# A change to a kernel

A Trainium2 kernel in raw Bass. Each change is traced through the code before it is run; then its result is given, and at the end why.

## The inputs

From the reference program:

~~~python
D_MODEL = 1024
BATCH = 1
SEQ = 512
DEPTH = 2
PLE_DIM = 256
FOX_HEADS = 8
FOX_HEAD_DIM = 64
FOX_WIDTH = FOX_HEADS * FOX_HEAD_DIM
HG_HEADS = 4
HG_KEY_DIM = 128
HG_VAL_DIM = 128
HG_WIDTH = HG_HEADS * HG_VAL_DIM
MIX_WIDTH = FOX_WIDTH + HG_WIDTH
IN_COLS = 3 * FOX_WIDTH + FOX_HEADS + 4 * HG_WIDTH
QUERY_BLOCK = 128
HG_CHUNK = 32
PEER_HEADS = 8
PEER_N_KEYS = 128
PEER_N_EXPERTS = PEER_N_KEYS * PEER_N_KEYS
PEER_QUERY_DIM = 256
PEER_HALF_DIM = PEER_QUERY_DIM // 2
PEER_TOPK = 16
PEER_TOKEN_BLOCK = 128
DEEPNORM_ALPHA = (2 * DEPTH) ** 0.25
DEEPNORM_BETA = (8 * DEPTH) ** -0.25
LN_EPS = 1e-5
RMS_EPS = 1e-6
MASK_VALUE = -1e30
LB_FLOOR = 1e-30
kernel_name = 'hybrid_fox_hgrn2_peer_deepnorm'
_drawn_inputs = setup_inputs
def setup_inputs(seed: int = 0) -> dict:
    key = jax.random.key(seed)
    ks = jax.random.split(key, 24)
    def nrm(k, shape, std):
        return std * jax.random.normal(k, shape, jnp.float32)
    beta = DEEPNORM_BETA
    col_scale = jnp.concatenate([
        jnp.ones((2 * FOX_WIDTH,), jnp.float32),
        jnp.full((FOX_WIDTH,), beta, jnp.float32),
        jnp.ones((FOX_HEADS + 2 * HG_WIDTH,), jnp.float32),
        jnp.full((HG_WIDTH,), beta, jnp.float32),
        jnp.ones((HG_WIDTH,), jnp.float32)])
    return {
        'x': nrm(ks[0], (BATCH, SEQ, D_MODEL), 1.0),
        'p': nrm(ks[1], (DEPTH, BATCH, SEQ, PLE_DIM), 1.0),
        'emb_ln_g': 1.0 + nrm(ks[2], (D_MODEL,), 0.02),
        'emb_ln_b': nrm(ks[3], (D_MODEL,), 0.02),
        'w_in': nrm(ks[4], (DEPTH, D_MODEL, IN_COLS), D_MODEL ** -0.5) * col_scale,
        'fox_fb': 1.0 + nrm(ks[5], (DEPTH, FOX_HEADS), 0.5),
        'fox_norm_g': 1.0 + nrm(ks[6], (DEPTH, FOX_WIDTH), 0.02),
        'hg_lb_logits': nrm(ks[7], (DEPTH, HG_HEADS * HG_KEY_DIM), 0.5),
        'hg_norm_g': 1.0 + nrm(ks[8], (DEPTH, HG_WIDTH), 0.02),
        'w_out': nrm(ks[9], (DEPTH, MIX_WIDTH, D_MODEL), beta * MIX_WIDTH ** -0.5),
        'ln1_g': 1.0 + nrm(ks[10], (DEPTH, D_MODEL), 0.02),
        'ln1_b': nrm(ks[11], (DEPTH, D_MODEL), 0.02),
        'peer_wq': nrm(ks[12], (DEPTH, D_MODEL, PEER_HEADS * PEER_QUERY_DIM), D_MODEL ** -0.5),
        'peer_keys': nrm(ks[13], (DEPTH, PEER_HEADS, 2, PEER_N_KEYS, PEER_HALF_DIM), PEER_HALF_DIM ** -0.5),
        'peer_u': nrm(ks[14], (DEPTH, PEER_N_EXPERTS, D_MODEL), D_MODEL ** -0.5),
        'peer_v': nrm(ks[15], (DEPTH, PEER_N_EXPERTS, D_MODEL), beta * PEER_HEADS ** -0.5),
        'ple_gate_w': nrm(ks[16], (DEPTH, D_MODEL, D_MODEL), D_MODEL ** -0.5),
        'ple_w': nrm(ks[17], (DEPTH, PLE_DIM, D_MODEL), beta * PLE_DIM ** -0.5),
        'ln2_g': 1.0 + nrm(ks[18], (DEPTH, D_MODEL), 0.02),
        'ln2_b': nrm(ks[19], (DEPTH, D_MODEL), 0.02),
    }
def setup_inputs(seed=0):
    import zlib
    import numpy as np
    out = dict(_drawn_inputs(seed))
    spreads = {}
    factors = {'fox_norm_g': 5.213, 'hg_norm_g': 7.826}
    for name, (base, spread) in spreads.items():
        noise = np.random.default_rng([zlib.crc32(name.encode()), seed]).standard_normal(out[name].shape)
        drawn = base * np.exp(spread * noise) if base else spread * noise
        out[name] = __import__('jax').numpy.asarray(drawn.astype(out[name].dtype))
    for name, factor in factors.items():
        out[name] = (out[name] * factor).astype(out[name].dtype)
    return out
~~~

## The kernel

This version passes the check below. Parts that the changes do not touch are left out, as marked.

~~~python
from contextlib import ExitStack
import concourse.bass as bass
from concourse import mybir
P = 128
T = 512
D = 1024
NT = T // P
NC = D // P
FH, FD = 8, 64
FW = FH * FD
HH, HD = 4, 128
HW = HH * HD
IN_COLS = 3 * FW + FH + 4 * HW
PH, NK, TOPK = 8, 128, 16
NE = NK * NK
SLOTS = PH * TOPK
PLE = 256
BANKS = 8
PANEL = 512
KC = NC // 2
RING = 4
GROUP = 4
UPANELS = NK // GROUP
CHUNK = 4
TB = P // 4
DT = T - P
BLOCKS = DT // TB
PAIR = 2
NG = DT // CHUNK
FIRST_CHUNK = 26
TURNS = {FIRST_CHUNK - 4: 1, FIRST_CHUNK + 28: 2, FIRST_CHUNK + 60: 3}
EARLY_DOTS = 2
# ... lines 33 to 39 stand in the diff
URING, VRING = 3, 4
ABANKS, GBANKS, IOTA_BANK = (4, 5, 0), (1, 2), 3
SIGMOID_BANKS = (0, 1, 2, 4, 5)
PLE_BANKS = (1, 2, 0, 5, 3, 6, 4, 7)
# ... lines 44 to 49 left out
CAND = sum(STAIR)
# ... lines 51 to 61 left out
    def __init__(self, sem, per_layer, before=0):
        self.sem, self.per_layer, self.before, self.made = sem, per_layer, before, 0
def build(nc, x, pT, emb_g, emb_b, w_in, fox_fb, fox_g, lbl, hg_g, w_out, ln1_g, ln1_b,
          wq, keysT, u, v, u_rows, v_rows, gate_w, ple_w, ln2_g, ln2_b, biases, consts, out):
    DEPTH = w_in.shape[0]
    ALPHA = (2 * DEPTH) ** 0.25
    SCALE = FD ** -0.5
    act_dram = nc.dram_tensor("act_scratch", (DEPTH, UPANELS, P, GROUP * DT), F32).ap()
    gate_dram = nc.dram_tensor("gate_scratch", (DEPTH, BLOCKS, P, NK, TB), F32).ap()
# ... lines 71 to 81 left out
    with ExitStack() as ctx:
        def sb(name, shape, dt=F32):
            return ctx.enter_context(nc.sbuf_tensor(name, shape, dt))
        names = []
        def sig(name, per_layer, before=0):
            s = Signal(ctx.enter_context(nc.semaphore(name)), per_layer, before)
            names.append((name, s))
            return s
        ps = ctx.enter_context(nc.psum_tensor("ps", [P, BANKS, 512], F32))
        h = sb("h", [P, NT, D])
        with ExitStack() as shared:
            hT_hi, hT_lo = (shared.enter_context(nc.sbuf_tensor(n, [P, NC, T], F32R)) for n in ("hT_hi", "hT_lo"))
        rows_mem = sb("rows_mem", [P, VBUF, D])
        panel = sb("panel", [P, 2, KC * PANEL])
        lng = sb("lng", [P, 2, D])
        ng = sb("ng", [P, 2, 512])
        pTs = sb("pTs", [P, 2, T])
        cst = sb("cst", [P, consts.shape[1]])
        cb = sb("cb", [P, 2 * P], BF16)
        def half(name, n):
            return shared.enter_context(nc.sbuf_tensor(name, [P, n], F32R))
        with ExitStack() as shared:
            u_hi, u_lo = (half(n, URING * D)[:].rearrange("p (b c n) -> p b c n", b=URING, c=NC)
                          for n in ("u_hi", "u_lo"))
        with ExitStack() as shared:
            half("below_w", 8192)
            w_hi, w_lo = (half(n, GROUP * DT)[:].rearrange("p (g t) -> p g t", g=GROUP) for n in ("w_hi", "w_lo"))
            half("below_v", 1024)
            v_hi, v_lo = (half(n, VRING * D)[:].rearrange("p (g d) -> p g d", g=VRING) for n in ("v_hi", "v_lo"))
        with ExitStack() as shared:
# ... lines 112 to 120 stand in the diff
        head_row = sb("head_row", [FD + LOW_ROW + FH, FH], F32R)
        ff_bias = sb("ff_bias", [FH, 1])
        stat = sb("stat", [P, NT, 12])
        mv = sb("mv", [P, NT, 2])
        rstd = sb("rstd", [P, NT])
        biases_s = sb("biases_s", [P, 1 + 2 * DEPTH, NC])
        ident = cst[:, 0:128]
# ... lines 128 to 131 left out
        zeros = reset[:, 0:1].to_broadcast([P, PANEL])
        ident_b, cmask_b = cb[:, 0:128], cb[:, 128:256]
        def part(at, *shape):
            n = 1
            for s in shape:
                n *= s
            ap = arena[:, at:at + n]
            if len(shape) == 2:
                return ap.rearrange("p (a b) -> p a b", b=shape[1])
            if len(shape) == 3:
                return ap.rearrange("p (a b c) -> p a b c", b=shape[1], c=shape[2])
            return ap
        fqT = part(0, 4, T)
        fkT = part(2048, 4, T)
        fv = part(4096, NT, FW)
        gt = [part(2048 * j, HH, T) for j in range(3)]
        hqT = part(7168, HH, T)
        kT = part(9216, HH, T)
        b = part(11264, HH, T)
        hi = part(13312, NT, HW)
        silu = part(15360, NT, HW)
        qe = part(17408, HH, T)
        kd = part(19456, HH, T)
        mix = part(21504, NT, D)
        pqT = part(0, 2 * PH, T)
        keys_s = part(9600, 2 * PH, NK)
        def scores(i):
            return part(16384 + i * 2048, 2 * PH * NK)
        gact = part(6144, GROUP, DT)
        tabT = part(7680, 3, DT)
# ... lines 162 to 169 stand in the diff
        wgt0 = part(12160, SLOTS)
        gmat = arena[:, 12288:20480].rearrange("p (b i t) -> p b i t", b=2, i=NK)
        def wact(q):
            return part((23552, 0, 3072, 20480)[q % WSLOTS] if q else 6144, GROUP, DT)
        def gin(q):
            return part((6144, 1536, 4608, 22016)[q % WSLOTS] if q else 20480, BLOCKS, GROUP, TB)
# ... lines 176 to 179 left out
        u_rows_in = [part(24576, D), lng[:, 0, :], lng[:, 1, :], ng[:].rearrange("p a d -> p (a d)"),
                     pTs[:].rearrange("p a t -> p (a t)")]
        v_rows_in = [rows_mem[:, k, :] for k in range(VBUF)]
        def zed_pieces(hd):
# ... lines 184 to 186 left out
            return [lng[:].rearrange("p a (l t) -> p (a l) t", t=T),
                    pTs[:], part(6144, 1, T)]
# ... lines 189 to 202 left out
        AT = rows_mem[:, 4, 0:4 * P].rearrange("p (a g n) -> p a g n", a=2, n=P)
# ... lines 204 to 215 left out
        iota_ps = ps[:, IOTA_BANK, 0:NK]
# ... lines 217 to 229 left out
        sel_u = sb("sel_u", [P, PH, TOPK], U32)
        sel_p = sb("sel_p", [P, PH, TOPK])
        expert = sb("expert", [P, SLOTS])
        table = sb("table", [P, 3, SLOTS])
        gate = table[:, 2, :].rearrange("p (h k) -> p h k", k=TOPK)
        gate_e = sb("gate_e", [P, PH, TOPK])
        gsum = sb("gsum", [P, 2, PH])
# ... lines 237 to 252 left out
        h_biased = sig("h_biased", 2 * NT)
        lb_shift = sig("lb_shift", 0, 1)
        lb_exp = sig("lb_exp", 0, 1)
# ... lines 256 to 262 stand in the diff
        hT_lo_ready = sig("hT_lo_ready", 3 * NC)
        ring_hi_ready = sig("ring_hi_ready", SPLITS)
        ring_lo_ready = sig("ring_lo_ready", SPLITS)
# ... lines 266 to 311 left out
        gate_sig = sig("gate_sig", 8)
# ... lines 313 to 321 left out
        table_ready = sig("table_ready", NT - 1)
        table_turned = sig("table_turned", NT - 1)
        tab_ready = sig("tab_ready", NT - 1)
# ... lines 325 to 327 left out
        gelu_done = sig("gelu_done", NK)
        u_hi_ready = sig("u_hi_ready", NK)
        u_lo_ready = sig("u_lo_ready", NK)
        act_out = [sig(f"act_out{r}", 16 * (UPANELS - 1)) for r in range(2)]
# ... lines 332 to 337 stand in the diff
        gate_in = [sig(f"gate_in{r}", 16 * len(range(r + 1, UPANELS, WSLOTS))) for r in range(WSLOTS)]
        last_gates = sig("last_gates", BLOCKS)
        w_first = sig("w_first", GROUP)
# ... lines 341 to 351 left out
        u_row_in = [sig(f"u_row_in{k}", 16 * len(range(k, SLOTS, UBUF))) for k in range(UBUF)]
        v_row_in = [sig(f"v_row_in{k}", 16 * len(range(k, SLOTS, VBUF))) for k in range(VBUF)]
        dotted = sig("dotted", SLOTS)
        gelu0_done = sig("gelu0_done", 1)
        wgt0_ready = sig("wgt0_ready", 1)
        rows_added = sig("rows_added", SLOTS)
# ... lines 358 to 364 left out
            def mark(self, ins, s, n=1):
                ins.then_inc(s.sem, n)
                s.made += n
                return s.made - self.layer * s.per_layer
            def link(self, ins, s):
                self.need(s, self.mark(ins, s))
        def product(pr, n):
            if n % 4 < 3:
                pr.need(products, n // 4 * 3 + n % 4 + 1)
            else:
# ... lines 375 to 383 stand in the diff
        G_PROJ = G_T1 + NC
        G_T2 = 0
        G_OUT = G_T2 + NC
        G_T3 = G_OUT + 8
        G_Q = G_T3 + NC
        Q_AT, S_AT = (0, 4, 12, 20), (8, 16, 24, 28)
        def bank(g):
            return ps[:, g % BANKS, :]
        def head_tile(s):
            return 2 * (s // (2 * NT)) + s % 2, s // 2 % NT
        def fox_s_bank(s):
            return ps[:, (0, 5)[s % 2], :]
        fox_t_bank, fox_o_bank = ps[:, 6, :], ps[:, 7, :]
        def level_bank(half):
            return ps[:, 1 + half, :]
        decay_bank, hg_o_bank = ps[:, 3, :], ps[:, 4, :]
        @block.sync
        def _(sp):
# ... lines 402 to 408 left out
            for layer in range(0, DEPTH):
# ... lines 410 to 455 left out
                for j in range(NK):
                    if j == 6 * TILE_SLOTS:
                        sp.wait_ge(dotted.sem, layer * dotted.per_layer + SLOTS)
# ... lines 459 to 467 left out
        def _(pe):
            pe.wait_ge(const_in.sem, 16)
            for layer in range(0, DEPTH):
# ... lines 471 to 478 left out
                def turn(src, g0, n, tiles_before=None):
                    o = [take(g0 + c, (hT_lo_ready, n * NC + c + 1)) for c in range(NC)]
                    for i in range(NT):
                        if tiles_before is not None:
                            pe.wait_ge(h_ready.sem, layer * h_ready.per_layer + h_ready.before + tiles_before + i + 1)
                        for c in range(NC):
                            mm = nc.tensor.transpose(o[c][:, i * P:(i + 1) * P], src[:, i, c * P:(c + 1) * P], ident)
                            if i == NT - 1:
                                pr.mark(mm, turned)
                def turned_in(n, c):
                    pe.wait_ge(hT_lo_ready.sem, layer * hT_lo_ready.per_layer + n * NC + c + 1)
# ... lines 490 to 495 left out
                def matmul3(o, lhs, rhs, start, stop):
                    for n, (a, b_) in enumerate(((1, 0), (0, 1), (0, 0))):
                        mm = nc.tensor.matmul(o, lhs[a], rhs[b_], start=(start and n == 0), stop=(stop and n == 2))
                    return mm
                def project(bank_for, by_token, after_turn=None, tiles_last=False):
                    o4 = []
                    for c in range(NC - RING if tiles_last else NC):
# ... lines 503 to 505 left out
                        for m in range(4):
                            if c == 0:
                                o4.append(bank_for(m))
                            if by_token:
                                mm = matmul3(o4[m], [x_[:, c, m * P:(m + 1) * P] for x_ in (hT_hi, hT_lo)], w,
                                             c == 0, c == NC - 1)
                            else:
                                mm = matmul3(o4[m], [x_[:, m * P:(m + 1) * P] for x_ in w],
# ... lines 514 to 519 left out
                    if tiles_last:
                        late = []
                        for m in range(4):
                            for c in range(NC - RING, NC):
# ... lines 524 to 526 left out
                                mm = matmul3(o4[m], [x_[:, c, m * P:(m + 1) * P] for x_ in (hT_hi, hT_lo)],
# ... lines 528 to 536 left out
                for part_ in range(2):
                    w = next_chunk()
                    for c in range(4):
                        turned_in(0, 4 * part_ + c)
                        mm = matmul3(o, [x_[:, c * P:(c + 1) * P] for x_ in w],
# ... lines 542 to 574 left out
                def fox_turn(s):
# ... lines 576 to 578 left out
                    for j in range(head_tile(s)[1] + 1):
                        mm = nc.tensor.transpose(fox_t_bank[:, j * P:(j + 1) * P], probs[:, s % 2, j * P:(j + 1) * P],
                                                 ident)
                    pr.mark(mm, probs_turned)
                def fox_values(s):
# ... lines 584 to 587 left out
                    for j in range(i + 1):
                        mm = nc.tensor.matmul(fox_o_bank[:, 0:FD], probsT[:, s % 2, j * P:(j + 1) * P],
                                              fv[:, j, hd * FD:(hd + 1) * FD], start=(j == 0), stop=(j == i))
                    pr.mark(mm, pv_done)
                def level_products(j):
                    hd, i = j // NT, j % NT
                    toks = slice(i * P, (i + 1) * P)
# ... lines 595 to 599 left out
                    for lev in range(MASKED):
                        kk, qq = (level(lev), level(lev)) if lev else (kT[:, hd, toks], hqT[:, hd, toks])
                        mm = nc.tensor.matmul(level_bank(lev // 3)[:, lev % 3 * P:(lev % 3 + 1) * P], kk, qq,
# ... lines 603 to 616 left out
                def hg_outputs(j):
# ... lines 618 to 627 left out
                    for g in range(2):
                        mm = nc.tensor.matmul(hg_o_bank[:, 0:HD], AT[:, j % 2, g, :], vv,
# ... lines 630 to 663 left out
                for g in range(8):
# ... lines 665 to 667 left out
                    for c in range(2):
                        mm = nc.tensor.matmul(ps[:, PLE_BANKS[g], :], pT_rows[:, c, i * P:(i + 1) * P],
# ... lines 670 to 682 left out
                def key_scores(k):
                    pe.wait_ge(pq_act.sem, layer * pq_act.per_layer + 2 * k + 2)
                    pe.wait_ge(pq_dve.sem, layer * pq_dve.per_layer + 2 * k + 2)
                    for i in range(NT):
                        o = take(G_Q + S_AT[k] + i, (score_sb, NT * k + i + 1))
                        for a in range(4):
                            mm = nc.tensor.matmul(o[:, a * NK:(a + 1) * NK],
                                                  pqT[:, 4 * k + a, i * P:(i + 1) * P],
                                                  keys_s[:, 4 * k + a, :], start=True, stop=True)
                        pr.mark(mm, key_scored)
# ... lines 693 to 702 left out
                def take5(g, release):
# ... lines 704 to 706 left out
                    freed.append(release)
                    return ps[:, SIGMOID_BANKS[g % 5], :]
                pe.wait_ge(score_sb.sem, layer * score_sb.per_layer + 4 * NT)
                for half in range(2):
                    project(lambda i: take5(4 * half + i, (gate_sig, 4 * half + i + 1)), True)
                for j in range(NK):
                    pe.wait_ge(u_lo_ready.sem, layer * u_lo_ready.per_layer + j + 1)
                    if j < 3:
                        pe.wait_ge(gate_sig.sem, layer * gate_sig.per_layer + 4 + j)
# ... lines 716 to 744 stand in the diff
                    return matmul3(bank(2 * i + half), [x_[:, j % GROUP, i * P:(i + 1) * P] for x_ in (w_hi, w_lo)],
                                   [x_[:, j % VRING, half * 512:(half + 1) * 512] for x_ in (v_hi, v_lo)],
                                   j == 0, j == NK - 1)
                for j in range(NK - GROUP):
                    need_v_lo(pr, j)
                    pe.wait_ge(w_lo_ready.sem, layer * w_lo_ready.per_layer + j + 1)
                    for k in range(6):
                        i, half = k // 2, k % 2
                        if j == 0 and k in ABANKS:
                            pe.wait_ge(gelu_done.sem, layer * gelu_done.per_layer
                                       + max(u for u in range(NK) if ABANKS[u % 3] == k) + 1)
                        mm = second(j, i, half)
                    pr.mark(mm, y_done)
                for i in range(3):
                    for j in range(NK - GROUP, NK):
# ... lines 760 to 762 left out
                        for half in range(2):
                            mm = second(j, i, half)
                        if i == 2:
                            pr.mark(mm, y_done)
                    if i < 2:
                        pr.mark(mm, y_tile)
        @block.scalar
        def _(act):
            for i in range(NT):
# ... lines 772 to 774 left out
                nc.scalar.activation(h[:, i, :], h[:, i, :], ACT.Copy, scale=rstd[:, i:i + 1]).then_inc(h_ready.sem, 1)
            act.wait_ge(biases_in.sem, 16)
            for layer in range(0, DEPTH):
                pr = Program(act, layer)
                def turn(g0, n):
                    for c in range(NC):
                        act.wait_ge(turned.sem, layer * turned.per_layer + n * NC + c + 1)
# ... lines 782 to 815 left out
                for hd in range(HH):
                    for i in range(NT):
                        last = nc.scalar.activation(kd[:, hd, i * P:(i + 1) * P], b[:, hd, i * P:(i + 1) * P], ACT.Exp,
                                                    scale=-1.0, bias=b[:, hd, (i + 1) * P - 1:(i + 1) * P])
# ... lines 820 to 835 left out
                def fox_exps(s):
# ... lines 837 to 841 left out
                    pr.mark(nc.scalar.activation(probs[:, s % 2, 0:n], fox_s_bank(s)[:, 0:n], ACT.Exp,
                                                 scale=SCALE, bias=nmax[:, s % 2:s % 2 + 1],
# ... lines 844 to 850 left out
                def fox_scaled(s):
# ... lines 852 to 854 left out
                    pr.mark(nc.scalar.activation(mix[:, i, hd * FD:(hd + 1) * FD], fox_o_bank[:, 0:FD], ACT.Copy,
                                                 scale=rinv[:, s % 2:s % 2 + 1]), fox_out)
# ... lines 857 to 927 left out
                pr.mark(nc.scalar.copy(iota_ps, iota), iota_ready)
                act.wait_ge(h_biased.sem, layer * h_biased.per_layer + NT + 1)
                pr.mark(nc.scalar.copy(x_rows, h[:, 0, :]), x_ready)
                def split_u(j):
                    act.wait_ge(u_in[j % TILE_SLOTS].sem, layer * u_in[j % TILE_SLOTS].per_layer + 16 * (j // TILE_SLOTS + 1))
                    pr.mark(nc.scalar.copy(u_hi[:, j % URING].rearrange("p c n -> p (c n)"), u_tile(j)), u_hi_ready)
                for g in range(8):
# ... lines 935 to 941 left out
                    pr.mark(nc.scalar.activation(ple_gate[:, i, :], ps[:, SIGMOID_BANKS[g % 5], :], ACT.Sigmoid), gate_sig)
# ... lines 943 to 945 left out
                def activations(j):
                    n, g = j // GROUP, j % GROUP
                    if g % PAIR == 0 and n > 0:
                        act.wait_ge(act_out[g // PAIR].sem, layer * act_out[g // PAIR].per_layer + 16 * n)
                    pr.mark(nc.scalar.activation(gact[:, g, :], a_bank(j)[:, 0:DT], ACT.Gelu), gelu_done)
                    if g % PAIR == PAIR - 1 and n < UPANELS - 1:
                        act.wait_ge(gelu_done.sem, layer * gelu_done.per_layer + j + 1)
                        g0 = g - PAIR + 1
# ... lines 954 to 980 stand in the diff
                    if j < VRING:
                        for r in range(2):
                            act.wait_ge(g_out[r].sem, layer * g_out[r].per_layer + 16 * BLOCKS // 2)
                    else:
                        act.wait_ge(y_done.sem, layer * y_done.per_layer + j - VRING + 1)
                    pr.mark(nc.scalar.copy(v_hi[:, j % VRING], v_tile(j)), v_hi_ready)
                def fetch(q):
# ... lines 988 to 990 left out
                    pr.mark(act.dma_start(gin(q).rearrange("p j g t -> p j (g t)"),
                                          gate_dram[layer, :, :, n * GROUP:(n + 1) * GROUP, :]
                                          .rearrange("j p g t -> p j (g t)")), gate_in[r], 16)
                def split_w(j):
                    n, g = j // GROUP, j % GROUP
# ... lines 996 to 999 left out
                    if j >= GROUP:
                        act.wait_ge(y_done.sem, layer * y_done.per_layer + j - GROUP + 1)
                    pr.mark(nc.scalar.copy(w_hi[:, g], wact(n)[:, g]), w_hi_ready)
                EXPONENTIALS = {18: 1, FIRST_CHUNK + 11: 2, FIRST_CHUNK + 51: 3}
                for j in range(2, URING):
                    split_u(j)
                for j in range(NK):
# ... lines 1007 to 1025 stand in the diff
                        split_w(0)
                        split_w(1)
                split_v(URING - 1)
                for r in range(2):
                    act.wait_ge(act_out[r].sem, layer * act_out[r].per_layer + 16 * (UPANELS - 1))
                fetch(1)
                for j in range(NK):
# ... lines 1033 to 1040 left out
                    if j == LATE_DOTS:
                        act.wait_ge(dotted.sem, layer * dotted.per_layer + SLOTS)
                        pr.mark(nc.scalar.activation(wgt0, act0, ACT.Gelu), gelu0_done)
                    if j % GROUP == 2 and j > 2 and j // GROUP + WSLOTS - 1 < UPANELS:
                        act.wait_ge(w_lo_ready.sem, layer * w_lo_ready.per_layer + j // GROUP * GROUP)
                        fetch(j // GROUP + WSLOTS - 1)
# ... lines 1047 to 1052 left out
        def _(pool):
            pool.wait_ge(const_in.sem, 16)
            pool.sem_inc(ring_used.sem, ring_used.before)
            for layer in range(0, DEPTH):
                pr = Program(pool, layer)
                def split(src, n, e):
# ... lines 1059 to 1061 left out
                    nc.gpsimd.tensor_tensor(r_hi[:, at], src, zeros, ALU.subtract).then_inc(ring_hi_ready.sem, 1)
                    pool.wait_ge(ring_hi_ready.sem, layer * SPLITS + n)
                    nc.gpsimd.tensor_tensor(r_lo[:, at], src, r_hi[:, at].bitcast(F32),
                                            ALU.subtract).then_inc(ring_lo_ready.sem, 1)
# ... lines 1066 to 1078 left out
                pool.wait_ge(turned.sem, layer * turned.per_layer + 2 * NC)
# ... lines 1080 to 1129 left out
        def _(dve):
            before = [0]
            def first(ins):
                ins.then_inc(dve_step.sem, 1)
                before[0] += 1
                dve.wait_ge(dve_step.sem, before[0])
# ... lines 1136 to 1138 left out
            for i in range(NT):
# ... lines 1140 to 1144 left out
                nc.vector.tensor_scalar(rstd[:, i:i + 1], mv[:, i, 1:2], LN_EPS, None, ALU.add).then_inc(var_ready.sem, 1)
# ... lines 1146 to 1151 left out
            def set_up():
# ... lines 1153 to 1167 left out
                nc.vector.tensor_copy(ident_b, ident).then_inc(casts.sem, 1)
                for r in (LOW_ROW, FD, FD + LOW_ROW):
                    nc.vector.tensor_copy(head_row[r:r + FH, :], ident[0:FH, 0:FH])
                nc.vector.tensor_copy(head_row[0:FH, :], ident[0:FH, 0:FH]).then_inc(casts.sem, 1)
# ... lines 1172 to 1188 left out
            for layer in range(0, DEPTH):
                pr = Program(dve, layer)
                def step(ins):
                    n = pr.mark(ins, dve_step)
                    dve.wait_ge(dve_step.sem, layer * dve_step.per_layer + dve_step.before + n)
                def root(ins):
                    pr.need(root_ready, pr.mark(ins, var_ready))
                def turn(g0, n):
                    for c in range(NC):
                        dve.wait_ge(hT_hi_ready.sem, layer * hT_hi_ready.per_layer + n * NC + c + 1)
# ... lines 1199 to 1206 left out
                def biased(i, n):
                    dve.wait_ge(turned.sem, layer * turned.per_layer + n * NC + NC)
# ... lines 1209 to 1349 left out
                for j in range(NH + 1):
# ... lines 1351 to 1354 left out
                    if j < NH:
                        fox_max(2 * j + 1)
                        masked(j)
                        ahead, turn_ = j // NT + 1, j % NT
# ... lines 1359 to 1429 left out
                def key_tops(i, q, part_):
# ... lines 1431 to 1433 left out
                    at_ = slice(0, 8) if first8 else slice(8, 16)
# ... lines 1435 to 1446 left out
                def routing(i, k):
# ... lines 1448 to 1465 left out
                    if k in (6, 7):
                        at_ = slice(8 * (k - 6), 8 * (k - 6) + 8)
# ... lines 1468 to 1493 left out
                    if k == 17 and i > 0:
# ... lines 1495 to 1498 left out
                        if i > 1:
                            dve.wait_ge(table_turned.sem, layer * table_turned.per_layer + i - 1)
                        step(nc.vector.tensor_copy(table[:, 0:2, :], exp_u[:]))
                    if k == 18:
                        dve.wait_ge(sel_exp.sem, layer * sel_exp.per_layer + i + 1)
                        step(nc.vector.tensor_reduce(gsum[:, 0, :], gate_e[:], AX_X, ALU.add))
                        step(nc.vector.reciprocal(gsum[:, 1, :], gsum[:, 0, :]))
                        to = gate0.rearrange("p (h k) -> p h k", k=TOPK) if i == 0 else gate
                        last = nc.vector.tensor_tensor(to, gate_e[:], gsum[:, 1, :].rearrange("p (h o) -> p h o", o=1)
                                                       .to_broadcast([P, PH, TOPK]), ALU.mult)
                        if i > 0:
                            pr.need(table_ready, pr.mark(last, table_ready))
                        else:
                            step(last)
                def ple(g):
                    half, i = g // 4, g % 4
                    gg, hh = ple_gate[:, i, :], h[:, i, half * 512:(half + 1) * 512]
                    dve.wait_ge(gate_sig.sem, layer * gate_sig.per_layer + g + 1)
# ... lines 1517 to 1522 left out
                    dve.wait_ge(ple_mul.sem, layer * ple_mul.per_layer + g + 1)
                    pr.mark(nc.vector.scalar_tensor_tensor(out=hh, in0=hh, scalar=ALPHA, in1=gg,
                                                           op0=ALU.mult, op1=ALU.add), acc_init)
# ... lines 1526 to 1531 stand in the diff
                        places = tabT[:, n:n + 1, k * CHUNK:(k + 1) * CHUNK].rearrange("p o c -> p c o")
                        last = nc.vector.tensor_tensor(hot[:, k % 2], iota_ps.rearrange("p (o n) -> p o n", o=1)
# ... lines 1534 to 1539 stand in the diff
                    dve.wait_ge(u_row_in[s % UBUF].sem, layer * u_row_in[s % UBUF].per_layer + 16 * (s // UBUF + 1))
                    pr.mark(nc.vector.tensor_tensor_reduce(out=spare, in0=u_rows_in[s % UBUF], in1=x_rows, scale=1.0,
                                                           scalar=0.0, op0=ALU.mult, op1=ALU.add,
                                                           accum_out=act0[:, s:s + 1]), dotted)
# ... lines 1544 to 1563 left out
                    routing(1, k)
                for q in range(2):
                    for part_ in range(5):
                        key_tops(2, q, part_)
# ... lines 1568 to 1573 stand in the diff
                            key_tops(2, 2 + part_ // 5, part_ % 5)
                    if 6 <= k < 20:
                        routing(2, k - 1)
                    if 27 <= k < 47:
                        key_tops(3, (k - 27) // 5, (k - 27) % 5)
                    if 46 <= k < 60:
# ... lines 1580 to 1586 stand in the diff
                    r, n = landed(q)
                    dve.wait_ge(act_in[r].sem, layer * act_in[r].per_layer + n)
                    dve.wait_ge(gate_in[r].sem, layer * gate_in[r].per_layer + n)
                    ww = wact(q).rearrange("p g (j t) -> p g j t", t=TB)
                    pr.mark(nc.vector.tensor_tensor(ww, ww, gin(q).rearrange("p j g t -> p g j t"), ALU.mult),
                            w_ready)
                def weights_first(g):
                    if g == 0:
                        dve.wait_ge(last_gates.sem, layer * last_gates.per_layer + BLOCKS)
                    dve.wait_ge(gelu_done.sem, layer * gelu_done.per_layer + NK - GROUP + g + 1)
                    ww = wact(0)[:, g].rearrange("p (j t) -> p j t", t=TB)
                    pr.mark(nc.vector.tensor_tensor(ww, ww, gin(0)[:, :, g], ALU.mult), w_first)
                def low_w(j):
                    dve.wait_ge(w_hi_ready.sem, layer * w_hi_ready.per_layer + j + 1)
                    pr.mark(nc.vector.tensor_tensor(w_lo[:, j % GROUP], wact(j // GROUP)[:, j % GROUP],
                                                    w_hi[:, j % GROUP].bitcast(F32), ALU.subtract), w_lo_ready)
                def low_v(j):
                    if j % 2 == 0:
                        dve.wait_ge(v_hi_ready.sem, layer * v_hi_ready.per_layer + j + 1)
                        pr.mark(nc.vector.tensor_tensor(v_lo[:, j % VRING], v_tile(j), v_hi[:, j % VRING].bitcast(F32),
                                                        ALU.subtract), v_lo_even)
# ... lines 1608 to 1624 left out
                for j in range(NK):
# ... lines 1626 to 1633 left out
                    if j == LATE_DOTS:
                        dve.wait_ge(dotted.sem, layer * dotted.per_layer + SLOTS)
# ... lines 1636 to 1644 left out
                def row_variance():
                    dve.wait_ge(rows_added.sem, layer * rows_added.per_layer + SLOTS)
# ... lines 1647 to 1680 left out
def constants():
    import numpy as np
    r = np.arange(P)
    ident = np.eye(P)
# ... lines 1685 to 1732 left out
~~~

## The check

Each version is built for the chip and then run in the instruction-level simulator with its race detector on. The run must end, and the outputs must be finite and agree with the reference within bounds. A version can fail by a data race, a semaphore race, a deadlock, NaN or inf, wrong values, a read of memory that it has not written, or a refusal by the build. The simulator fills memory that was never written with NaN and refuses most reads of bytes that still belong to an earlier tile.

## Change 1, to the kernel above

~~~diff
--- before.py
+++ after.py
@@ -33,7 +33,9 @@
 LATE_DOTS = 6
 DOTS = [EARLY_DOTS]
 for chunk_ in range(NK - FIRST_CHUNK):
-    DOTS.append(min(DOTS[-1] + 1 + (chunk_ >= 58 and chunk_ % 2 == 0), SLOTS - LATE_DOTS))
+    routed_beside = chunk_ < 20 or 46 <= chunk_ < 60
+    DOTS.append(min(DOTS[-1] + 1 + (chunk_ >= 60 and chunk_ % 2 == 0) + (20 <= chunk_ < 46 and chunk_ % 4 == 3)
+                    - (routed_beside and chunk_ % 3 == 2), SLOTS - LATE_DOTS))
 FIRST_GATHER = 11
 ADDED = [min(SLOTS, max(0, (tile_ - LATE_DOTS) * SLOTS // (NK - 1 - GROUP - LATE_DOTS))) for tile_ in range(NK)]
 UBUF, VBUF = 5, 8
@@ -112,9 +114,16 @@
             half("below_ring2", 12288)
             ring2_hi, ring2_lo = half("ring2_hi", RING * PANEL), half("ring2_lo", RING * PANEL)
         with ExitStack() as shared:
+            half("below_hots", 9600)
+            hot1 = half("hot1", 2 * CHUNK * NK)[:].rearrange("p (b c k) -> p b c k", b=2, c=CHUNK)
+            gated = half("gated", 2 * CHUNK * NK)[:].rearrange("p (c r k) -> p c r k", c=CHUNK, r=2)
+            gate_hi = [half(f"gate_hi{k}", P) for k in range(1)]
+        with ExitStack() as shared:
             half("between", 21504)
             ring_hi, ring_lo = half("ring_hi", RING * PANEL), half("ring_lo", RING * PANEL)
         arena = sb("arena", [P, 25600])
+        hot2 = sb("hot2", [P, 2, CHUNK, NK], BF16)
+        gate_hi.append(sb("gate_hi1", [P, P], F32R))
         work = sb("work", [P, 2048])
         negc_parts = sb("negc_parts", [FD + LOW_ROW + FH, T], F32R)
         negc_hi, negc_lo = ([negc_parts[r:r + FH, :] for r in (at, FD + at)] for at in (0, LOW_ROW))
@@ -162,8 +171,6 @@
         top = part(8832, 2, 2 * PH, TOPK)
         kdT = sb("kdT", [P, 2, P])
         top_i = [part(9344, 2 * PH, TOPK), kdT[:].rearrange("p a (b k) -> p (a b) k", k=TOPK)]
-        hot1 = part(9600, 2, CHUNK, NK)
-        hot2 = part(10624, 2, CHUNK, NK)
         idx0 = arena[:, 11776:11904].bitcast(U32)
         gate0 = part(11904, SLOTS)
         act0 = part(12032, SLOTS)
@@ -256,7 +263,7 @@
         var_ready = sig("var_ready", 2 + 2 * NT, NT)
         root_ready = sig("root_ready", 2 + 2 * NT, NT)
         casts = sig("casts", 0, 3)
-        dve_step = sig("dve_step", 317, 3 * NT)
+        dve_step = sig("dve_step", 320, 3 * NT)
         act_step = sig("act_step", 1)
         turned = sig("turned", 3 * NC)
         hT_hi_ready = sig("hT_hi_ready", 3 * NC)
@@ -332,6 +339,7 @@
         hot_made = sig("hot_made", NG)
         hot_ready = sig("hot_ready", NG)
         g_full = sig("g_full", NG)
+        g_half = sig("g_half", NG)
         g_kept = sig("g_kept", NG)
         g_out = [sig(f"g_out{r}", 16 * BLOCKS // 2) for r in range(2)]
         act_in = [sig(f"act_in{r}", 16 * len(range(r + 1, UPANELS, WSLOTS))) for r in range(WSLOTS)]
@@ -375,9 +383,8 @@
                 pr.need(ring_used, 2 + 2 * KC * (n // 4 + 1))
         def a_bank(j):
             return ps[:, ABANKS[j % 3], :]
-        def g_bank(k):
-            return ps[:, GBANKS[k % 2], :]
-        table_bank = ps[:, GBANKS[1], :]
+        chunk_banks = ps[:, GBANKS[0]:GBANKS[1] + 1, :].rearrange("p b (c r n) -> p (b c) r n", c=2, r=2)
+        table_bank = ps[:, GBANKS[0], :]
         def need_v_lo(pr, j):
             pr.need(v_lo_odd if j % 2 else v_lo_even, j // 2 + 1)
         G_T1 = 0
@@ -716,29 +723,30 @@
                     else:
                         pe.wait_ge(gelu_done.sem, layer * gelu_done.per_layer + j - 2)
                     for c in range(NC):
+                        if j in TURNS and c == NC // 2:
+                            i = TURNS[j]
+                            pe.wait_ge(table_ready.sem, layer * table_ready.per_layer + i)
+                            if j > FIRST_CHUNK:
+                                pe.wait_ge(g_kept.sem, layer * g_kept.per_layer + j - FIRST_CHUNK)
+                            else:
+                                pe.wait_ge(gate_sig.sem, layer * gate_sig.per_layer + 8)
+                            for k in range(3):
+                                mm = nc.tensor.transpose(table_bank[:, k * P:(k + 1) * P], table[:, k, :], ident)
+                            pr.mark(mm, table_turned)
                         mm = matmul3(a_bank(j)[:, 0:DT], [x_[:, j % URING, c, :] for x_ in (u_hi, u_lo)],
                                      [x_[:, c, P:T] for x_ in (hT_hi, hT_lo)], c == 0, c == NC - 1)
                     pr.mark(mm, a_full)
-                    if j in TURNS:
-                        i = TURNS[j]
-                        pe.wait_ge(table_ready.sem, layer * table_ready.per_layer + i)
-                        if j > FIRST_CHUNK:
-                            pe.wait_ge(g_kept.sem, layer * g_kept.per_layer + j - FIRST_CHUNK)
-                        else:
-                            pe.wait_ge(gate_sig.sem, layer * gate_sig.per_layer + 8)
-                        for k in range(3):
-                            mm = nc.tensor.transpose(table_bank[:, k * P:(k + 1) * P], table[:, k, :], ident)
-                        pr.mark(mm, table_turned)
                     if 0 <= j - FIRST_CHUNK < NG:
                         k = j - FIRST_CHUNK
                         pe.wait_ge(hot_ready.sem, layer * hot_ready.per_layer + k + 1)
-                        if k >= 2:
-                            pe.wait_ge(g_kept.sem, layer * g_kept.per_layer + k - 1)
-                        if j - 1 in TURNS or j - 5 in TURNS:
-                            pe.wait_ge(tab_ready.sem, layer * tab_ready.per_layer + sum(turn_ < j for turn_ in TURNS))
+                        if k >= 1:
+                            pe.wait_ge(g_kept.sem, layer * g_kept.per_layer + k)
+                        if k == 0 or j in TURNS:
+                            pe.wait_ge(tab_ready.sem, layer * tab_ready.per_layer + sum(turn_ <= j for turn_ in TURNS))
                         for c in range(CHUNK):
-                            mm = nc.tensor.matmul(g_bank(k)[:, c * NK:(c + 1) * NK],
-                                                  hot1[:, k % 2, c, :], hot2[:, k % 2, c, :], start=True, stop=True)
+                            mm = nc.tensor.matmul(chunk_banks[:, c].rearrange("p r n -> p (r n)"), hot1[:, k % 2, c],
+                                                  gated[:, c].rearrange("p r n -> p (r n)"),
+                                                  start=True, stop=True)
                         pr.mark(mm, g_full)
                 pe.wait_ge(g_kept.sem, layer * g_kept.per_layer + NG)
                 def second(j, i, half):
@@ -954,27 +962,26 @@
                         pr.mark(act.dma_start(act_dram[layer, n, :, g0 * DT:(g + 1) * DT],
                                               gact[:, g0:g + 1].rearrange("p g t -> p (g t)")),
                                 act_out[g // PAIR], 16)
-                def keep_gates(k):
+                def keep_half(k):
                     b_, at_ = k // 8, k % 8 * CHUNK
                     if k % 8 == 0 and b_ >= 2:
                         act.wait_ge(g_out[b_ % 2].sem, layer * g_out[b_ % 2].per_layer + 16 * (b_ // 2))
                         act.wait_ge(last_gates.sem, layer * last_gates.per_layer + b_ - 1)
                     act.wait_ge(g_full.sem, layer * g_full.per_layer + k + 1)
                     pr.mark(nc.scalar.copy(gmat[:, b_ % 2, :, at_:at_ + CHUNK],
-                                           g_bank(k).rearrange("p (c n) -> p n c", c=CHUNK)), g_kept)
-                    if k % 8 == 7:
-                        act.wait_ge(g_kept.sem, layer * g_kept.per_layer + k + 1)
-                        pr.mark(act.dma_start(gate_dram[layer, b_].rearrange("p a t -> p (a t)"),
-                                              gmat[:, b_ % 2].rearrange("p a t -> p (a t)")), g_out[b_ % 2], 16)
-                        pr.mark(nc.scalar.copy(gin(0)[:, b_], gmat[:, b_ % 2, NK - GROUP:NK, :]), last_gates)
+                                           chunk_banks[:, :, 0, :].rearrange("p c n -> p n c")), g_half)
+                def send_gates(b_):
+                    act.wait_ge(g_kept.sem, layer * g_kept.per_layer + 8 * b_ + 8)
+                    pr.mark(act.dma_start(gate_dram[layer, b_].rearrange("p a t -> p (a t)"),
+                                          gmat[:, b_ % 2].rearrange("p a t -> p (a t)")), g_out[b_ % 2], 16)
+                    pr.mark(nc.scalar.copy(gin(0)[:, b_], gmat[:, b_ % 2, NK - GROUP:NK, :]), last_gates)
                 def weigh_hots(k):
-                    if k % 32 == 0:
-                        act.wait_ge(tab_ready.sem, layer * tab_ready.per_layer + k // 32 + 1)
                     act.wait_ge(hot_made.sem, layer * hot_made.per_layer + k + 1)
                     for c in range(CHUNK):
                         t = k * CHUNK + c
-                        last = nc.scalar.activation(hot2[:, k % 2, c, :], hot2[:, k % 2, c, :], ACT.Copy,
-                                                    scale=tabT[:, 2, t:t + 1])
+                        high = gate_hi[t // P % 2][:, t % P:t % P + 1].bitcast(F32)
+                        for half, scale in enumerate((high, tabT[:, 2, t:t + 1])):
+                            last = nc.scalar.activation(gated[:, c, half], hot2[:, k % 2, c], ACT.Copy, scale=scale)
                     pr.mark(last, hot_ready)
                 def split_v(j):
                     act.wait_ge(v_in[j % TILE_SLOTS].sem, layer * v_in[j % TILE_SLOTS].per_layer + 16 * (j // TILE_SLOTS + 1))
@@ -1007,19 +1014,21 @@
                     if j in EXPONENTIALS:
                         act.wait_ge(sel_shift.sem, layer * sel_shift.per_layer + EXPONENTIALS[j] + 1)
                         pr.mark(nc.scalar.activation(gate_e[:], gate_e[:], ACT.Exp), sel_exp)
+                    if j in TURNS:
+                        i = TURNS[j]
+                        act.wait_ge(table_turned.sem, layer * table_turned.per_layer + i)
+                        pr.mark(nc.scalar.copy(tabT[:, :, (i - 1) * P:i * P], table_bank[:, 0:3 * P]
+                                               .rearrange("p (k t) -> p k t", k=3)), tab_ready)
                     act.wait_ge(a_full.sem, layer * a_full.per_layer + j + 1)
                     if j + URING < NK:
                         split_u(j + URING)
                     elif j < NK - 1:
                         split_v(j + URING - NK)
                     activations(j)
-                    if j in TURNS:
-                        i = TURNS[j]
-                        act.wait_ge(table_turned.sem, layer * table_turned.per_layer + i)
-                        pr.mark(nc.scalar.copy(tabT[:, :, (i - 1) * P:i * P], table_bank[:, 0:3 * P]
-                                               .rearrange("p (k t) -> p k t", k=3)), tab_ready)
                     if 0 <= j - FIRST_CHUNK < NG:
-                        keep_gates(j - FIRST_CHUNK)
+                        keep_half(j - FIRST_CHUNK)
+                    if 8 <= j - FIRST_CHUNK <= NG and (j - FIRST_CHUNK) % 8 == 0:
+                        send_gates((j - FIRST_CHUNK) // 8 - 1)
                     if 0 <= j + 1 - FIRST_CHUNK < NG:
                         weigh_hots(j + 1 - FIRST_CHUNK)
                     if j == NK - 2:
@@ -1526,6 +1535,10 @@
                 def one_hots(k):
                     if k % 32 == 0:
                         dve.wait_ge(tab_ready.sem, layer * tab_ready.per_layer + k // 32 + 1)
+                        toks = slice(k * CHUNK, k * CHUNK + P)
+                        high = gate_hi[k // 32 % 2]
+                        step(nc.vector.tensor_copy(high[:], tabT[:, 2, toks]))
+                        nc.vector.tensor_tensor(tabT[:, 2, toks], tabT[:, 2, toks], high[:].bitcast(F32), ALU.subtract)
                     if k >= 2:
                         dve.wait_ge(g_full.sem, layer * g_full.per_layer + k - 1)
                     for n, hot in enumerate((hot1, hot2)):
@@ -1534,6 +1547,12 @@
                                                        .to_broadcast([P, CHUNK, NK]),
                                                        places.to_broadcast([P, CHUNK, NK]), ALU.is_equal)
                     pr.mark(last, hot_made)
+                def keep_gates(k):
+                    b_, at_ = k // 8, k % 8 * CHUNK
+                    dve.wait_ge(g_half.sem, layer * g_half.per_layer + k + 1)
+                    kept = gmat[:, b_ % 2, :, at_:at_ + CHUNK]
+                    pr.mark(nc.vector.tensor_tensor(kept, chunk_banks[:, :, 1, :].rearrange("p c n -> p n c"), kept,
+                                                    ALU.add), g_kept)
                 def dot(s):
                     if s > 0:
                         dve.wait_ge(dotted.sem, layer * dotted.per_layer + s)
@@ -1568,6 +1587,8 @@
                 for s in range(EARLY_DOTS):
                     dot(s)
                 for k in range(NG):
+                    if k >= 2:
+                        keep_gates(k - 2)
                     one_hots(k)
                     if k < 5:
                         for part_ in (2 * k, 2 * k + 1):
@@ -1580,7 +1601,11 @@
                         routing(3, k - 41)
                     for s in range(DOTS[k], DOTS[k + 1]):
                         dot(s)
-                for s in range(DOTS[NG], SLOTS - LATE_DOTS):
+                for k in (NG - 2, NG - 1):
+                    keep_gates(k)
+                    for s in range(DOTS[k + 2], DOTS[k + 3]):
+                        dot(s)
+                for s in range(DOTS[NG + 2], SLOTS - LATE_DOTS):
                     dot(s)
                 dve.wait_ge(acc_init.sem, layer * acc_init.per_layer + 8)
                 def weights(q):
~~~

### Trace

**Step 1. Hunks.**
- `DOTS` is paced differently, using `routed_beside`.
- A new shared overlay holds `hot1`, `gated` and `gate_hi[0]`. `hot2` (BF16) and `gate_hi1` become separate SBUF tensors.
- The old `hot1` and `hot2` parts go.
- `dve_step` goes from 317 to 320.
- `g_half` is new.
- `chunk_banks` spans PSUM banks 1 and 2, and `table_bank` moves from bank 2 to bank 1.
- PE: table transposes move to mid-product at `c == NC // 2`. Chunk waits become `g_kept` >= k and `tab_ready` at k=0 or turns. The moving operand is `gated`, 256 wide.
- ScalarE: `keep_half`, `send_gates`, two scalings in `weigh_hots`, and the table copy now ahead of `a_full`.
- VectorE: high/low gate split in `one_hots`, `keep_gates`, and loop placement.

**Step 2. Constants.** DT=384, NG=96, BLOCKS=12, FIRST_CHUNK=26, and TURNS={22:1, 54:2, 86:3}. The added `step(...)` runs at k=0, 32, 64, so 317+3=320 agrees. `DOTS` has 1+102=103 entries and the largest index read on VectorE is `DOTS[NG + 2]`=98. Each increment is 0, 1 or 2, so the list never falls. The ranges [k, k+1) for 0..95, then [96, 97), [97, 98), then the rest cover every dot from `EARLY_DOTS` up to `SLOTS - LATE_DOTS` once.

**Step 3. Overlay addresses, in 4-byte columns.** `below_hots` ends at 9600, `hot1` takes 9600–10624, `gated` 10624–11648, and `gate_hi[0]` 11648–11776. `idx0` starts at 11776, so nothing overlaps it. `keys_s` is 9600–11648, used earlier. `gmat` starts at 12288. Whether an omitted `part` sits at 11648 cannot be seen; the printed ones of this phase leave it free. `w_hi` (8192–9728) and `w_lo` (9728–11264) come later: `split_w(0)` is at j=126, after chunk 95 at j=121.

Do 2 KiB plus 512 bytes fit? Visible tensors: `h` to `pTs` 81,920, `cb` 512, `arena` 102,400, `work` 8,192, the small ones about 7,200. That is near 200,200 before `cst` and omitted tensors, against about 212,992 usable. With 2,560 added it is near 202,800. The omitted sizes prevent a total, so a small build risk stays open.

**Step 4. Operand legality.** `hot1` and `gated` are both F32R, written as F32R by VectorE and ScalarE. The output `chunk_banks[:, c]` is 256 fp32, inside one bank: c=0,1 in bank 1, c=2,3 in bank 2. The view steps 256 within a bank and 512 between, so `(b c)` merges. `start=True` clears has-written bits for the whole bank, but not data (the Trainium skill's PSUM page), and each output is a complete one-matmul group, so the second matmul in a bank harms nothing. `keep_gates` has one PSUM input and one SBUF input, which is legal, and its [P, 128, 4] shapes agree.

**Step 5. Values.** `high` is the gate rounded to F32R, and `tabT` row 2 becomes gate minus high. `gated` half 0 is one-hot × high, half 1 one-hot × low. `hot2` in BF16 holds only 0 and 1, which is exact. ScalarE puts half 0 in `gmat` and VectorE adds half 1. The index `t // P % 2` equals `k // 32 % 2`, since t=4k+c.

**Step 6. Is the unmarked low subtraction visible to ScalarE?** The `step` orders its read of `high`. Its write to `tabT` precedes the instruction carrying `hot_made`, and the VectorE queue is strict FIFO with a drain per operation. `weigh_hots(k)` waits `hot_made` >= k+1. The removed `tab_ready` wait is implied, as `one_hots` waits for it at 0, 32, 64. The one-hots read rows 0 and 1, not row 2.

**Step 7. Single-buffered `gated`.** `weigh_hots(k+1)` overwrites it while PE might read chunk k. At j=26+k ScalarE issues `keep_half(k)` first, with `g_full` >= k+1, so PE has finished. `weigh_hots(0)` at j=25 has no earlier reader in its layer's chunk loop. `hot1[k%2]` and `hot2[k%2]` are rewritten after `g_full` >= k-1, meaning chunk k-2 is complete; its `hot_ready` preceded that. `gate_hi[0]` is rewritten at k=64, after `keep_gates(62)`, long after chunk 31.

**Step 8. PSUM banks 1 and 2.** PE writes chunk k after `g_kept` >= k; VectorE marks that after `g_half`, marked by ScalarE's read. The three accesses are serial, so no collision. Turn at j=22: `gate_sig` 8 frees bank 1. Turn at j=54: `g_kept` >= 28 covers chunks 0..27. ScalarE then reads bank 1, and chunk 28 waits `tab_ready` >= 2. At j=86 the numbers are 60 and 3. At j=26, `k == 0` asks for 1. The interrupted product accumulates in bank 4, 5 or 0, which a bank 1 transpose leaves alone.

**Step 9. Deadlock, steady state.** PE chunk k+1 needs `keep_gates(k)`, at VectorE trip k+2. That needs `one_hots(k+1)` (chunk k-1 full) and `keep_half(k)`, which ScalarE issues at j=26+k. ScalarE then needs only `one_hots(k+1)` before moving on. No cycle arises. At j=54 ScalarE waits for the turn before `a_full`; PE needs `g_kept` 28, from VectorE trip 29, which needs `keep_half(27)` at j=53. That is already issued. `table_ready` 2 comes at trip 19 and 3 at trip 59, early enough.

**Step 10. Exponentials.** ScalarE at j=37 waits `sel_shift` 3 with `keep_half(10)` issued last. VectorE can complete trip 12, `routing(2, 11)`; formerly it could complete trip 13. At j=77 the reach is `routing(3, 11)`. Which routing step marks `sel_shift` is left out. The top-16 selection shows at steps 6 and 7, so a shift by step 11 is plausible but not proved.

**Step 11. `gmat` and `send_gates`.** `send_gates(0)` runs at j-26=8 and waits `g_kept` >= 8, from trip 9, which needs only `keep_half(7)`. `keep_half(16)` waits `g_out[0]` >= 16 and `last_gates` >= 1, both from block 0. `send_gates(1)` follows `keep_half(16)`, but that writes the other buffer. The last, `send_gates(11)`, is at j=122, with `keep_gates(95)` after the loop. `split_v(0)` comes at j=125 and waits 96 on both `g_out`. The bytes are therefore sent before `v_hi` covers them.

**Step 12. Weighing.** No printed line shows a fault. Open are the omitted SBUF total and the unseen routing step for `sel_shift`, of which the hang would matter most. The riskiest new access is the reuse of single `gated` and banks 1 and 2, closed by `keep_half` ahead of `weigh_hots` and by `pe.wait_ge(g_kept.sem, ... + k)`. The forecast is a pass.

Verdict before the run: it passes the check (chance of passing: 77 in 100).

### Result

The version passed the check. It also gave the right result on a Trainium2 chip.

## Why change 1 passed

A near version failed with a data race:

~~~text
PsumBankConflict: PSUM bank conflict (core 0): PE WRITE(ps) and the earlier Activation READ(ps) both use PSUM bank 4, partitions 0-31, and nothing orders them: the earlier instruction is Activation instruction #353 and engine PE is only synchronized with Activation instructions through #348.
Prior Instruction I-20361 : ACT Activation out=[dt.float32@arena_set+6528:[[25600, 128], [1, 384]]] in=[dt.float32@ps_set+2048:[[4096, 128], [1, 384]], 0, 1, 0] func=ActivationFunctionType.Gelu  update:S[gelu_done]++1
[cut]
~~~

From that version to this one (the hunks that bear on the fault; 5 others are left out):

~~~diff
--- before.py
+++ after.py
@@ -384,6 +385,5 @@
             return ps[:, ABANKS[j % 3], :]
         chunk_banks = ps[:, GBANKS[0]:GBANKS[1] + 1, :].rearrange("p b (c r n) -> p (b c) r n", c=2, r=2)
-        def table_turn(k):
-            return ps[:, ABANKS[k], DT:DT + P]
+        table_bank = ps[:, GBANKS[0], :]
         def need_v_lo(pr, j):
             pr.need(v_lo_odd if j % 2 else v_lo_even, j // 2 + 1)
@@ -724,13 +724,17 @@
                         pe.wait_ge(gelu_done.sem, layer * gelu_done.per_layer + j - 2)
                     for c in range(NC):
+                        if j in TURNS and c == NC // 2:
+                            i = TURNS[j]
+                            pe.wait_ge(table_ready.sem, layer * table_ready.per_layer + i)
+                            if j > FIRST_CHUNK:
+                                pe.wait_ge(g_kept.sem, layer * g_kept.per_layer + j - FIRST_CHUNK)
+                            else:
+                                pe.wait_ge(gate_sig.sem, layer * gate_sig.per_layer + 8)
+                            for k in range(3):
+                                mm = nc.tensor.transpose(table_bank[:, k * P:(k + 1) * P], table[:, k, :], ident)
+                            pr.mark(mm, table_turned)
                         mm = matmul3(a_bank(j)[:, 0:DT], [x_[:, j % URING, c, :] for x_ in (u_hi, u_lo)],
                                      [x_[:, c, P:T] for x_ in (hT_hi, hT_lo)], c == 0, c == NC - 1)
                     pr.mark(mm, a_full)
-                    if j in TURNS:
-                        i = TURNS[j]
-                        pe.wait_ge(table_ready.sem, layer * table_ready.per_layer + i)
-                        for k in range(3):
-                            mm = nc.tensor.transpose(table_turn(k), table[:, k, :], ident)
-                        pr.mark(mm, table_turned)
                     if 0 <= j - FIRST_CHUNK < NG:
                         k = j - FIRST_CHUNK
@@ -738,9 +742,9 @@
                         if k >= 1:
                             pe.wait_ge(g_kept.sem, layer * g_kept.per_layer + k)
-                        else:
-                            pe.wait_ge(gate_sig.sem, layer * gate_sig.per_layer + 8)
+                        if k == 0 or j in TURNS:
+                            pe.wait_ge(tab_ready.sem, layer * tab_ready.per_layer + sum(turn_ <= j for turn_ in TURNS))
                         for c in range(CHUNK):
-                            mm = nc.tensor.matmul(chunk_banks[:, c].rearrange("p r n -> p (r n)"), hots[:, k % 2, 0, c],
-                                                  gated[:, k % 2, c].rearrange("p r n -> p (r n)"),
+                            mm = nc.tensor.matmul(chunk_banks[:, c].rearrange("p r n -> p (r n)"), hot1[:, k % 2, c],
+                                                  gated[:, c].rearrange("p r n -> p (r n)"),
                                                   start=True, stop=True)
                         pr.mark(mm, g_full)
~~~

The most breakable point is the table transpose on PE: it needs a PSUM bank that no other engine is still reading. This version puts all three transposes in `ps[:, GBANKS[0], :]`, bank 1, behind `g_kept` at j=54 and 86 (28 and 60) or `gate_sig` 8 at j=22. ScalarE's copy out is closed by `if k == 0 or j in TURNS:` and its `tab_ready` wait, before the next chunk writes bank 1.

The near version wrote `ps[:, ABANKS[k], DT:DT + P]`: banks 4, 5 and 0, the Gelu banks, in columns past `DT`. Its transposes followed the product with only the `table_ready` wait added. The message's Gelu reads bank 4 (offset 2048) and writes arena 6528 = 6144 + 384, so g=1; it is likely j=21 (21%3=0, 21%4=1). At j=22 the product's wait is `gelu_done` >= 20, which covers Gelu 0 to 19. Gelu 21 could still be reading bank 4.

The deciding rule is from the message and the Trainium skill's PSUM page: two engines on one bank and quadrant collide even in disjoint columns. Here the interrupted product owns bank 5, 4 or 0, and the transposes leave those alone.

The trace in hindsight. The forecast was right. Step 8 decided it: its waits, 28 and 60, and the banks recount correctly. Step 11 is false in "which needs only `keep_half(7)`": `keep_gates(7)` also follows trip 8 on VectorE, whose `one_hots(8)` waits `g_full` >= 7, and the trips before it, whose dots wait `u_row_in` (trip 8 itself has no dot, since `DOTS[9]` equals `DOTS[8]`). The absence of a cycle there stands.

Step 3's space total and overlay neighbours, and step 10's `sel_shift` mark, rested on left-out lines. The pass settles that the build fits and that no hang occurs; the chip's right result agrees. Step 6 leaned on a "drain per operation", which the VectorE page says is not a visibility fence; in-order completion up to `hot_made` is what it needs.

To carry over. When PE writes are moved into a PSUM bank, list every engine that reads that bank and check the awaited count covers its latest read, even if the columns are disjoint.
